# A change to a kernel

A Trainium2 kernel in raw Bass. Each change is traced through the code before it is run; then its result is given, and at the end why.

## The inputs

From the reference program:

~~~python
D_MODEL = 1024
BATCH = 1
SEQ = 256
DEPTH = 2
N_MIXERS = 2
N_EVEN = (DEPTH + 1) // 2
N_ODD = DEPTH // 2
NORM_EPS = 1e-6
RWKV_HEAD_DIM = 64
RWKV_HEADS = D_MODEL // RWKV_HEAD_DIM
LORA_DECAY = 64
LORA_AAA = 64
LORA_MV = 32
LORA_GATE = 160
LNX_EPS = 64e-5
N_SHIFT_MIX = 6
S5_GROUP = 16
S5_GROUPS = D_MODEL // S5_GROUP
S5_STATE = 64
S5_DT_MIN = 1e-3
S5_DT_MAX = 1e-1
S5_EIG_MAX = -1e-4
D_FF = 2816
N_EXPERTS = 8
TOP_K = 2
D_EXPERT = 3584
MOE_BLOCK = 256
kernel_name = 'rwkv7_s5_moe_hybrid'
~~~

The reference program's inputs, by name, type and shape:

~~~text
x: float32 [1, 256, 1024]
norm_mix: float32 [2, 1024]
norm_ffn: float32 [2, 1024]
final_norm: float32 [1024]
rwkv_mu: float32 [1, 6, 1024]
rwkv_w_rkv: float32 [1, 3, 1024, 1024]
rwkv_w0: float32 [1, 1024]
rwkv_w1: float32 [1, 1024, 64]
rwkv_w2: float32 [1, 64, 1024]
rwkv_a0: float32 [1, 1024]
rwkv_a1: float32 [1, 1024, 64]
rwkv_a2: float32 [1, 64, 1024]
rwkv_g1: float32 [1, 1024, 160]
rwkv_g2: float32 [1, 160, 1024]
rwkv_k_k: float32 [1, 1024]
rwkv_k_a: float32 [1, 1024]
rwkv_r_k: float32 [1, 16, 64]
rwkv_lnx_w: float32 [1, 1024]
rwkv_lnx_b: float32 [1, 1024]
rwkv_w_o: float32 [1, 1024, 1024]
rwkv_v0: float32 [0, 1024]
rwkv_v1: float32 [0, 1024, 32]
rwkv_v2: float32 [0, 32, 1024]
s5_lam_re: float32 [1, 64, 64]
s5_lam_im: float32 [1, 64, 64]
s5_log_step: float32 [1, 64]
s5_b_re: float32 [1, 64, 64, 16]
s5_b_im: float32 [1, 64, 64, 16]
s5_c_re: float32 [1, 64, 16, 64]
s5_c_im: float32 [1, 64, 16, 64]
s5_d: float32 [1, 1024]
s5_w_glu: float32 [1, 1024, 2048]
s5_b_glu: float32 [1, 2048]
ffn_gate: float32 [1, 1024, 2816]
ffn_up: float32 [1, 1024, 2816]
ffn_down: float32 [1, 2816, 1024]
moe_router: float32 [1, 1024, 8]
moe_gate: float32 [1, 8, 1024, 3584]
moe_up: float32 [1, 8, 1024, 3584]
moe_down: float32 [1, 8, 3584, 1024]
~~~

## The kernel

This version passes the check below. Parts that the changes do not touch are left out, as marked.

~~~python
from contextlib import ExitStack
import math
import numpy as np
import concourse.bass as bass
from concourse import mybir
F32 = mybir.dt.float32
I32 = mybir.dt.int32
U32 = mybir.dt.uint32
ALU = mybir.AluOpType
ACT = mybir.ActivationFunctionType
F32R = mybir.dt.float32r
AX_X = mybir.AxisListType.X
P = 128
D = 1024
T = 256
KC = D // P
HEADS, HD = 16, 64
FF, FE, NEXP = 2816, 3584, 8
STATES = 64
CH = 64
NORM_EPS, LNX_EPS = 1e-6, 64e-5
DECAY = math.exp(-0.5)
MAGIC = 1.5 * 2.0 ** 23
TWO_PI = 6.283185
# ... lines 25 to 31 stand in the diff
NQ = 4
CHUNKS = T // STEP
FM = FE // P
NP = FM // 2
PAIR_SLOT = (0, 1, 2, 3, 0, 1, 2, 0, 1, 2, 0, 1, 2, 3)
WIDE, NARROW = 3 * D, 2 * D
LEVELS = 6
PARAMS = ["mix0", "mix1", "ffn0", "ffn1", "final", "mu0", "mu1", "mu2", "mu3", "mu4", "mu5", "w0", "a0",
          "k_k", "k_a", "r_k", "ln_w", "ln_b", "s5_d", "glu_a", "glu_b"]
C_ID, C_ONE, C_HEAD, C_M2, C_EYE, C_LVL = 0, 128, 256, 384, 512, 576
# ... lines 42 to 48 left out
SUM = slice(32, 32 + HEADS)
# ... lines 50 to 71 left out
def build(nc, xT, prm_d, con_d, wsq, wffn, wglu, wmoe, lora1_d, lora2_d, s5p_d, s5b_d, s5c_d, rout_d, out_d):
    with ExitStack() as ctx:
        base = 16512
        usable = 229368
        def at(name, shape, dt, off_kb=None, off=None):
            o = base + (int(off_kb * 1024) if off is None else off)
            n = int(np.prod(shape[1:])) * 4
            assert o + n <= usable, (name, o, n)
            return nc.alloc_sbuf_tensor_at(name, shape, dt, offset=o)
        names = {}
        def S(name):
            if name not in names:
# ... lines 84 to 89 stand in the diff
        WLO = at("WLO", [P, 2, WIDE], F32R, 48)
        GLUW = at("GLUW", [P, NGLU, NARROW], F32, 8)
        HT = at("HT", [P, KC, T], F32, 72)
        CON = at("CON", [P, C_END], F32, 80)
        PRM = at("PRM", [P, len(PARAMS) * KC], F32, off=80 * 1024 + C_END * 4)
        NT_OFF = 80 * 1024 + C_END * 4 + len(PARAMS) * KC * 4
        NT = at("NT", [P, T], F32, off=NT_OFF)
        ROUT = at("ROUT", [P, KC, 8], F32, off=NT_OFF + T * 4)
        RG = (NT_OFF + T * 4 + KC * 8 * 4 + 1023) // 1024
# ... lines 99 to 101 left out
        VV = at("VV", [P, KC, T], F32, r(16))
        SG = at("SG", [P, KC, T], F32, r(24))
        AG = at("AG", [P, KC, T], F32, r(32))
        KK = at("KK", [P, KC, T], F32, r(40))
        CS = at("CS", [P, KC, T], F32, r(48))
        WD = at("WD", [P, KC, T], F32, r(56))
        XW = at("XW", [P, KC, T], F32, r(48))
        XA = at("XA", [P, KC, T], F32, r(56))
        XK = at("XK", [P, KC, T], F32, r(64))
# ... lines 111 to 116 stand in the diff
        LORA2 = at("LORA2", [P, 3, D], F32, 57)
        TL = at("TL", [P, T], F32, 69)
        NV = at("NV", [P, T], F32, 69)
        TG = at("TG", [P, 2, T], F32, 70)
        KSQ = at("KSQ", [P, KC, T], F32, r(88))
        KAM = at("KAM", [P, KC, T], F32, r(96))
        T3 = at("T3", [P, KC, T], F32, r(80))
        AR = at("AR", [P, KC, 2, 2, 2, CH], F32, r(64))
        WC = at("WC", [P, KC, 4], F32, off=r(116) * 1024)
# ... lines 126 to 131 left out
        PA = [at(f"PA{n}", [P, 2, 8, 2, CH], F32, o) for n, o in enumerate((48, r(104)))]
# ... lines 133 to 135 left out
        LT = [at(f"LT{n}", [P, NG, 8, CH], F32, r(o)) for n, o in enumerate((56, 16))]
# ... lines 137 to 145 left out
        BD = [at(f"BD{n}", [P, 2, 32, 16], F32, o) for n, o in enumerate((r(0), r(4), r(8)))]
        CD = [at(f"CD{n}", [P, 2, 32, 16], F32, r(o)) for n, o in enumerate((96, 100, 104, 108))]
        BCT = [at(f"BCT{n}", [P, 32, 16], F32, r(o)) for n, o in enumerate((12, 14))]
# ... lines 149 to 152 left out
        BBT = [at(f"BBT{n}", [P, 2, KC, P], F32, r(o)) for n, o in enumerate((80, 104, 96, 56))]
        TAP = [at(f"TAP{n}", [P, 4, STEP, 32], F32, off=80 * 1024 + o * 4) for n, o in enumerate((C_RST, C_M2))]
# ... lines 155 to 176 left out
        EXA = [at(f"EXA{n}", [P, 2, NARROW], F32, o) for n, o in enumerate((r(0), r(16), r(32), 0))]
        EXB = [at(f"EXB{n}", [P, 2, D], F32, o) for n, o in enumerate((r(48), r(100), 16, r(64)))]
        LOA = [at(f"LOA{n}", [P, 2, NARROW], F32R, o) for n, o in enumerate((r(0), r(16), r(32), 0))]
        LOB = [at(f"LOB{n}", [P, 2, D], F32R, o) for n, o in enumerate((r(48), r(100), 16, r(64)))]
        WH = at("WH", [P, 4, WIDE], F32R, 24)
# ... lines 182 to 185 left out
        XTOK = at("XTOK", [P, 2, D], F32, r(72))
# ... lines 187 to 190 left out
        OH = at("OH", [P, D], F32R, r(92))
        OL = at("OL", [P, D], F32R, r(96))
# ... lines 193 to 205 left out
        def prm(name, j=None):
            o = PARAMS.index(name) * KC
            if j is None:
                return PRM[:, o:o + KC].unsqueeze(2).to_broadcast([P, KC, T])
            return PRM[:, o + j:o + j + 1]
        def half(bank, h):
            return PS[:, bank, h * T:(h + 1) * T]
        def flat(ap):
            return ap.rearrange("p a b -> p (a b)")
        def item(n):
            return RING[:, n % NRING, :], S(f"f_in{n % NRING}"), 16 * (n // NRING + 1)
# ... lines 217 to 223 stand in the diff
            return S(f"m{part}_in{slot}"), (b * PAIR_SLOT.count(slot) + turn) * 16
        def slot_before(p):
            return max(x for x in range(p - NP, p) if PAIR_SLOT[x % NP] == PAIR_SLOT[p])
        def after(b, p):
            return (b, p) if p < NP else (b + 1, p - NP)
        ROUNDS = {4: (0, 0), 5: (0, 2), 6: (None, 0), 8: (1, 0), 9: (1, 2), 10: (2, 0), 11: (2, 2), 12: (3, 0), 13: (3, 2)}
        TURNED = (0, 6, 10, 14)
        Y_BANK = (4, 0, 1, 2)
        RG_AT = (None, 0, 2, 1)
        G_BANK = (5, 6, 7, 3)
        W_BANK = (6, 0, 1, 2)
        norm_sum = [half(7, 0)] * 3 + [half(0, 0)] * 2
        halves = (slice(0, KC // 2), slice(KC // 2, KC))
# ... lines 237 to 245 left out
        def _(sp):
            for n, h in enumerate(halves):
# ... lines 248 to 250 left out
            def load(n, src):
                dest, landed, _ = item(n)
                sp.dma_start(dest[:, 0:src.shape[1]], src).then_inc(landed, 16)
            for n in range(NRING):
# ... lines 255 to 259 left out
            for n in range(NRING, NSQ):
                sp.wait_ge(S("used"), n - NRING + 1)
                load(n, wsq[ORDER[n]])
            for t in range(NFFN):
                if t < 2:
                    sp.wait_ge(S("used"), 15)
                else:
                    sp.wait_ge(S("f_alo"), 2 * (t - 1))
                sp.dma_start(FRA[:, t % 2, :], wffn[t][:, 0:NARROW]).then_inc(S(f"fa_in{t % 2}"), 16)
                if t >= 2:
                    sp.wait_ge(S("f_blo"), t - 1)
                sp.dma_start(FRB[:, t % 2, :], wffn[t][:, NARROW:WIDE]).then_inc(S(f"fb_in{t % 2}"), 16)
            sp.wait_ge(S("used"), NSQ + NFFN)
            for t in range(NGLU):
                sp.dma_start(GLUW[:, t, :], wglu[t]).then_inc(glu_in(t)[0], 16)
            def load_a(b, p, ex):
                two = wmoe[bass.ds(ex * FM + 2 * p, 2)].rearrange("e p c -> p e c")
                sp.dma_start(EXA[PAIR_SLOT[p]][:, :, :], two[:, :, 0:NARROW]).then_inc(expert_in("a", b, 2 * p)[0], 16)
            def load_b(b, p, ex):
                two = wmoe[bass.ds(ex * FM + 2 * p, 2)].rearrange("e p c -> p e c")
                sp.dma_start(EXB[PAIR_SLOT[p]][:, :, :], two[:, :, NARROW:WIDE]).then_inc(expert_in("b", b, 2 * p)[0], 16)
            def load_block(b, ex, first=False):
                for p in range(NP + 1):
                    if p < NP:
                        if not first or slot_before(p) >= 0:
# ... lines 285 to 288 left out
                    if p > 0:
                        if not first or slot_before(p - 1) >= 0:
# ... lines 291 to 302 left out
            for n, h in enumerate(halves):
# ... lines 304 to 307 left out
        def _(act):
# ... lines 309 to 313 left out
            for n, h in enumerate(halves):
                act.wait_ge(S(f"x_in{n}"), 16)
                square(0, XX, h)
            root(0)
            def project_out(m, part, dest):
                act.wait_ge(S("used"), 4 * m + part + 1)
                act.activation(flat(dest[:, 2 * part:2 * part + 2, :]), PS[:, part % 2, :], ACT.Copy)\
                   .then_inc(S("sq_out"), 1)
            def sigmoids(dest, name, bank):
# ... lines 323 to 330 stand in the diff
            act.activation(TL[64:128, :], PS[64:128, 2, 0:T], ACT.Copy).then_inc(S("lora_act"), 1)
# ... lines 332 to 340 stand in the diff
            sigmoids(AG, "a0", 4)
            def decays(g):
                pair = slice(2 * g, 2 * g + 2)
                act.wait_ge(S("cs"), 2 * g + 2)
                act.activation(flat(WD[:, pair, :]), flat(CS[:, pair, :]), ACT.Exp, scale=-DECAY).then_inc(S("expd"), 1)
                act.activation(flat(SG[:, pair, :]), flat(SG[:, pair, :]), ACT.Exp, scale=-DECAY).then_inc(S("expd"), 1)
# ... lines 347 to 360 stand in the diff
            for g in range(NG):
                pair = slice(2 * g, 2 * g + 2)
                for n, dest in enumerate((VT, KT, BT)):
                    act.wait_ge(S("t_ps"), 4 * g + n + 1)
                    act.activation(dest[:, pair, :, :].rearrange("p a b c -> p (a b c)"), PS[:, 4 + n, :], ACT.Copy)\
                       .then_inc(S("t_sb"), 1)
                act.wait_ge(S("t_ps"), 4 * g + 4)
                act.activation(PA[g // 2][:, g % 2, :, 1, :], PS[:, 7, :].rearrange("p (a b) -> p a b", b=CH), ACT.Copy)\
                   .then_inc(S("t_sb"), 1)
            for g in range(NG):
                act.wait_ge(S("pv_ps"), g + 1)
                act.activation(PA[g // 2][:, g % 2, :, 0, :], PS[:, g % 2, :].rearrange("p (a b) -> p a b", b=CH), ACT.Copy)\
                   .then_inc(S("pv_sb"), 1)
            for m in range(4 * (LEVELS - 1)):
                act.wait_ge(S("y_ps"), m + 1)
                act.activation(flat(YS[:, m % 4]), PS[:, m % 2, :], ACT.Copy).then_inc(S("y_sb"), 1)
            for g in range(NG):
                act.wait_ge(S("ug_ps"), g + 1)
                act.activation(PA[g // 2][:, g % 2, 0:4, :, :].rearrange("p a b c -> p (a b c)"), PS[:, 0, :], ACT.Copy)\
                   .then_inc(S("ug_act"), 1)
            for c in range(3):
                act.wait_ge(S("c_ps"), c + 1)
                act.activation(flat(SS[:, c]), PS[:, 5 + c, :], ACT.Copy).then_inc(S("s_sb"), 1)
            for g in range(2):
                act.wait_ge(S("yt_ps"), g + 1)
                act.activation(flat(YY[:, 2 * g:2 * g + 2, :]), PS[:, Y_BANK[g], :], ACT.Copy).then_inc(S("yt_act"), 1)
            for g in range(NG):
                pair = slice(2 * g, 2 * g + 2)
# ... lines 389 to 392 left out
            def ffn_hi_a(t, h):
                if h == 0:
                    act.wait_ge(S(f"fa_in{t % 2}"), 16 * (t // 2 + 1))
                cols = slice(h * D, (h + 1) * D)
                act.activation(WHI[:, t % 2, cols], FRA[:, t % 2, cols], ACT.Copy).then_inc(S("f_ahi"), 1)
            def ffn_hi_b(t):
                act.wait_ge(S(f"fb_in{t % 2}"), 16 * (t // 2 + 1))
                act.activation(WHI[:, t % 2, NARROW:WIDE], FRB[:, t % 2, :], ACT.Copy).then_inc(S("f_bhi"), 1)
            for t in range(4):
                act.wait_ge(S("h_out"), t + 1)
                square(1, SQB, slice(2 * t, 2 * t + 2))
            act.wait_ge(S("used"), 16)
# ... lines 405 to 408 left out
            for n in range(4):
                pair = slice(2 * n, 2 * n + 2)
                act.wait_ge(S("n_out"), 8 + 2 * (n + 1))
                act.activation(flat(FH[:, pair, :]), flat(HNF[:, pair, :]), ACT.Copy).then_inc(S("f_hi"), 1)
# ... lines 413 to 421 left out
            def expand(dest, src, m, scale=1.0):
                for h in range(2):
                    own = slice(h * STATES, (h + 1) * STATES)
                    act.activation(dest[own, m, :, 16 * h:16 * h + 16], src[own, m, :, :], ACT.Copy, scale=scale)\
                       .then_inc(S("blk"), 1)
            def turned_back(k, n):
# ... lines 428 to 430 left out
                act.activation(flat(BBT[k][:, n // 2, n % 2 * 4:n % 2 * 4 + 4, :]), PS[:, 3, :], ACT.Copy).then_inc(S("bt_sb"), 1)
            def tap_back(n):
                act.wait_ge(S("bb"), 10)
                act.wait_ge(S("bt_ps"), 4 + n + 1)
                act.activation(TAP[n][:, :, :, :].rearrange("p a b c -> p (a b c)"), PS[:, 3, :], ACT.Copy).then_inc(S("bt_sb"), 1)
            def round_back(t, x):
                if t in ROUNDS:
                    k, n = ROUNDS[t]
                    if k is None:
# ... lines 440 to 442 left out
            def between(t):
# ... lines 444 to 452 left out
                if t in (2, 7, 8, 10):
                    dest, src, ready = {2: (0, 1, 2), 7: (1, 2, 12), 8: (2, 1, 14), 10: (1, 2, 16)}[t]
                    act.wait_ge(S("bb"), ready)
# ... lines 456 to 459 left out
                    for m in range(2):
                        expand(BK[dest], BD[src], m)
# ... lines 462 to 466 left out
                if t in (16, 20):
                    n = (16, 20).index(t)
                    part = slice(NQ * n, NQ * n + NQ)
                    act.wait_ge(S("table"), NQ * (n + 1))
                    for x in (SIN, COS):
                        act.activation(flat(x[:, part, :]), flat(x[:, part, :]), ACT.Sin, scale=TWO_PI).then_inc(S("trig"), 1)
            for t in range(NFFN):
                act.wait_ge(S("f_ps"), t + 1)
                act.activation(FSG[:, t % 2, :], half(t % 3, 0), ACT.Silu).then_inc(S("f_silu"), 1)
                round_back(t, 0)
                if t + 2 < NFFN:
                    ffn_hi_a(t + 2, 0)
                act.wait_ge(S("f_mul"), t + 1)
                act.activation(FHH[:, t % 2, :], FHF[:, t % 2, :], ACT.Copy).then_inc(S("f_hh"), 1)
                if t + 2 < NFFN:
                    ffn_hi_a(t + 2, 1)
                if t + 1 < NFFN:
                    if t >= 1:
                        act.wait_ge(S("used"), NSQ + t)
# ... lines 486 to 488 left out
            for n, h in enumerate(halves):
# ... lines 490 to 495 left out
            def hi_a(b, n):
                act.wait_ge(*expert_in("a", b, n))
                act.activation(WH[:, n % 4, 0:NARROW], EXA[PAIR_SLOT[n // 2]][:, n % 2, :], ACT.Copy).then_inc(S("m_ahi"), 1)
            def hi_b(b, n):
                act.wait_ge(*expert_in("b", b, n))
                act.activation(WH[:, n % 4, NARROW:WIDE], EXB[PAIR_SLOT[n // 2]][:, n % 2, :], ACT.Copy).then_inc(S("m_bhi"), 1)
            for t in range(NGLU):
                act.wait_ge(S("glu_used"), t + 1)
                act.activation(GSG[:, t % 4, :], half(4 + t % 4, 1), ACT.Sigmoid, bias=prm("glu_b", t)).then_inc(S("g_sig"), 1)
                if t < NGLU - 1:
                    act.wait_ge(S("h_out"), 6 + t + 1)
                    square(3, SQG, slice(t, t + 1))
# ... lines 508 to 516 left out
            for b in range(2):
                act.wait_ge(S("xt_ps"), b + 1)
                act.activation(XTOK[:, b, :], flat(PS[:, 1 + 3 * b:3 + 3 * b, :]), ACT.Copy, scale=RT[:, b, 13, 0:1])\
# ... lines 520 to 522 left out
            def gathered(b):
                act.wait_ge(S("xg_ps"), b + 2)
                act.activation(flat(XGH[:, :, :]), flat(PS[:, 5:7, :]), ACT.Copy).then_inc(S("xg_hi"), 1)
# ... lines 526 to 529 left out
            def turned(b, p):
                act.wait_ge(S("ht_ps"), b * NP + p + 1)
                act.activation(flat(MHH[:, :, :]), PS[:, 4, 0:2 * P], ACT.Copy).then_inc(S("m_hh"), 1)
            def step(b, p, first, last):
                fresh = first and p == 0
# ... lines 535 to 539 left out
                if p == 0 and not first:
                    act.wait_ge(S("m_used"), b * NP)
                    act.activation(OH[:, :], flat(PS[:, 2:4, :]), ACT.Copy, scale=GSL[:, 0:1]).then_inc(S("o_hi"), 1)
# ... lines 543 to 550 left out
                if p == 3:
                    act.wait_ge(S("selt_ps"), b + 1)
                    act.activation(SELT[:, :], PS[:, 7, 0:T], ACT.Copy).then_inc(S("selt"), 1)
            def steps(b, first, last):
                for p in range(NP):
                    step(b, p, first, last)
            act.wait_ge(S("xg_ps"), 1)
            act.activation(flat(XGH[:, halves[0], :]), PS[:, 5, :], ACT.Copy).then_inc(S("xg_hi"), 1)
            act.wait_ge(S("xg_ps"), 2)
            act.activation(flat(XGH[:, halves[1], :]), PS[:, 6, :], ACT.Copy).then_inc(S("xg_hi"), 1)
# ... lines 561 to 570 left out
            act.activation(OH[:, :], flat(PS[:, 2:4, :]), ACT.Copy, scale=GSL[:, 0:1]).then_inc(S("o_hi"), 1)
            for n, h in enumerate(halves):
# ... lines 573 to 576 left out
        def _(pe):
            def norm_part(n, sq, part, start, stop, per=1):
                pe.wait_ge(S("sq"), (0, 2, 6, 8, 15)[n] + part + 1)
                for k in range(part * per, part * per + per):
# ... lines 581 to 590 left out
            def products(outs, w, x, ready=None, first=0):
                for h, out in enumerate(outs):
                    for k in range(KC):
                        if ready and h == 0:
                            pe.wait_ge(S(ready), first + k + 1)
                        mm = pe.matmul(out, w[:, h * D + k * P:h * D + (k + 1) * P], x[:, k, :], start=k == 0, stop=k == KC - 1)
                return mm
            def project(m, part, x):
                t = 4 * m + part
                w, landed, value = item(t)
                pe.wait_ge(landed, value)
# ... lines 602 to 609 stand in the diff
                return mm
            def lora_out(rows, bank):
                for j in range(KC):
                    mm = pe.matmul(half(bank + j // 2, j % 2), LORA2[rows, 0, j * P:(j + 1) * P], TL[rows, :],
                                   start=True, stop=True)
                mm.then_inc(S("lora2_mm"), 1)
            for part in range(4):
                project(0, part, XK)
            pe.wait_ge(S("lora_in"), 32)
            pe.wait_ge(S("mixed"), 16)
            lora_in(XW, (0, 64), PS[0:64, 2, 0:T]).then_inc(S("lora_mm"), 1)
            pe.wait_ge(S("mixed"), 24)
            lora_in(XA, (64, 128), PS[64:128, 2, 0:T]).then_inc(S("lora_mm"), 1)
            pe.wait_ge(S("mixed"), 32)
            lora_in(XG, (128, 256), half(3, 0))
# ... lines 625 to 634 stand in the diff
                mm.then_inc(S(done), 1)
            def sums_of_heads(src, bank, done):
                for j in range(KC):
                    mm = pe.matmul(PS[SUM, bank, 0:T], CON[:, C_HSEL + 16 * j:C_HSEL + 16 * j + 16], src[:, j, :],
                                   start=j == 0, stop=j == KC - 1)
                mm.then_inc(S(done), 1)
            def spread(bank, done):
                for j in range(KC):
                    mm = pe.matmul(half(bank + j // 2, j % 2), LORA2[SUM, 2, j * P:(j + 1) * P], NV[SUM, :],
                                   start=True, stop=True)
                mm.then_inc(S(done), 1)
# ... lines 646 to 658 stand in the diff
            project(2, 2, XV)
            project(2, 3, XV)
            rows = (slice(0, CH), slice(CH, P))
            units = [(jj, c2, hh) for jj in range(2) for c2 in range(2) for hh in range(2)]
            def unit_of(jj, c, hh):
                return 4 * jj + c // 2 * 2 + hh
            def local_products(g):
                for n, src in enumerate((AG, KQ)):
                    if g > 0:
                        pe.wait_ge(S("m_sb"), 4 * (g - 1) + 2 * n + 2)
                    for jj in range(2):
                        for c2 in range(2):
                            for odd in range(2):
                                for hh in range(2):
                                    j, c = 2 * g + jj, 2 * c2 + odd
                                    cols = (2 * jj + c2) * P
                                    mm = pe.matmul(PS[rows[odd], 2 * n + hh, cols:cols + P], src[rows[hh], j, c * CH:(c + 1) * CH],
                                                   AR[rows[hh], j, c2, :, 1 - odd, :], start=True, stop=True)
                    mm.then_inc(S("m_ps"), 1)
            def by_token(g):
                for n, src in enumerate((VV, WD, SG)):
                    if g > 0:
                        pe.wait_ge(S("t_sb"), 4 * (g - 1) + n + 1)
                    for jj in range(2):
                        for c2 in range(2):
                            cols = (2 * jj + c2) * P
                            tr = pe.transpose(PS[:, 4 + n, cols:cols + P], src[:, 2 * g + jj, c2 * P:(c2 + 1) * P], ident)
# ... lines 686 to 688 left out
                for jj in range(2):
                    for c2 in range(2):
                        cols = (2 * jj + c2) * P
                        tr = pe.transpose(PS[:, 7, cols:cols + P], flat(AR[:, 2 * g + jj, c2, 0, :, :]), ident)
# ... lines 693 to 758 left out
            def into_states(g):
# ... lines 760 to 764 left out
                for c in range(3):
                    tok, c2 = rows[c % 2], c // 2
                    for jj in range(2):
                        for hh in range(2):
                            j, n, hc = 2 * g + jj, unit_of(jj, c, hh), slice(hh * HD, (hh + 1) * HD)
# ... lines 770 to 779 left out
                for jj in range(2):
                    for c in (1, 2, 3):
                        for hh in range(2):
# ... lines 783 to 786 left out
                            cols = P + (jj if c == 2 else 2 * jj + c // 2) * CH
                            mm = pe.matmul(PS[rows[hh], bank, cols:cols + CH], ug[tok, g % 2, n, 1, :], MB[tok, 1, g, n, :],
# ... lines 789 to 799 left out
            def own_outputs(g, odd):
# ... lines 801 to 811 left out
                for jj in range(2):
                    for c2 in range(2):
                        for hh in range(2):
                            j, c = 2 * g + jj, 2 * c2 + odd
                            n, tok, hc = unit_of(jj, c, hh), rows[odd], slice(hh * HD, (hh + 1) * HD)
# ... lines 817 to 822 left out
            def gates(g):
# ... lines 824 to 827 left out
                for j in (2 * g, 2 * g + 1):
                    out = half(bank, j % 2)
# ... lines 830 to 845 left out
            pe.wait_ge(S("sq_out"), 12)
# ... lines 847 to 884 left out
            def sums_of_pair(g):
                pe.wait_ge(*((S("yt_act"), g + 1) if g < 2 else (S("yt_dve"), g - 1)))
                for j in (2 * g, 2 * g + 1):
                    mm = pe.matmul(half(Y_BANK[g], j % 2), head_ones, YY[:, j, :], start=True, stop=True)
# ... lines 889 to 896 left out
            def spread_pair(g):
                for j in (2 * g, 2 * g + 1):
                    mm = pe.matmul(half(Y_BANK[g], j % 2), LORA2[SUM, 2, j * P:(j + 1) * P], NV[SUM, :], start=True, stop=True)
# ... lines 900 to 910 left out
            for t in range(12, 16):
                w, landed, value = item(t)
                pe.wait_ge(landed, value)
                for h in range(2):
                    for k in range(KC):
# ... lines 916 to 919 left out
                        mm = pe.matmul(half(W_BANK[t - 12], h), w[:, h * D + k * P:h * D + (k + 1) * P], T1[:, k, :],
                                       start=k == 0, stop=k == KC - 1)
                mm.then_inc(S("used"), 1)
# ... lines 923 to 925 left out
            def three(out, w, first, xh, xl, k_count, start, stop, pairs=False):
                mm = None
                for k in range(k_count):
                    if pairs and k % 2 == 0:
                        pe.wait_ge(S("f_lo"), k // 2 + 1)
                    cols = slice(first + k * P, first + (k + 1) * P)
                    wh, wl = WHI[:, w, cols], WLO[:, w, cols]
                    for n, (a, b) in enumerate(((wh, xh(k)), (wh, xl(k)), (wl, xh(k)))):
# ... lines 934 to 936 left out
            def ffn_gate_up(t):
# ... lines 938 to 940 left out
                for h in range(2):
                    if t == 0 and h == 1:
                        pe.wait_ge(S("f_alo"), 2)
                    mm = three(half(t % 3, h), t % 2, h * D, lambda k: FH[:, k, :], lambda k: FL[:, k, :], KC, True, True,
                               t == 0 and h == 0)
                mm.then_inc(S("f_ps"), 1)
            def ffn_down(t):
                pe.wait_ge(S("f_blo"), t + 1)
                pe.wait_ge(S("f_hl"), t + 1)
                for n in range(KC):
                    mm = three(half(4 + n // 2, n % 2), t % 2, NARROW + n * P, lambda k: FHH[:, t % 2, :],
                               lambda k: FHL[:, t % 2, :], 1, t == 0 and n % 2 == 0, True)
                mm.then_inc(S("used"), 1)
            def turn_round(k, n):
# ... lines 955 to 958 left out
                for c in range(4):
                    first = 4 * (n % 2 * 4 + c)
                    tr = pe.transpose(PS[:, 3, c * P:(c + 1) * P], flat(BK[(0, 1, 2, 1)[k]][:, n // 2, first:first + 4, :]), ident)
# ... lines 962 to 972 left out
            def prepare(t, x):
                if t in ROUNDS:
                    k, n = ROUNDS[t]
                    if k is None:
# ... lines 977 to 979 left out
            for t in range(NFFN):
# ... lines 981 to 985 left out
            ffn_down(NFFN - 1)
# ... lines 987 to 989 left out
            strip = lambda q: slice(32 * q, 32 * q + 32)
            def drive(part):
                for cc in range(4):
                    c = 4 * part + cc
                    if part == 0 or cc == 0:
                        pe.wait_ge(S("n_out"), 16 + (c + 1 if part == 0 else KC))
                    for m in range(2):
                        for i in range(STEP):
                            for q in range(NQ):
                                first = m * T + cc * CHUNKS
                                mm = pe.matmul(PS[:, 4 * part + q, first:first + CHUNKS], BBT[STEP - 1 - i][strip(q), m, c, :],
# ... lines 1001 to 1004 left out
            def taps(part):
                for c in range(4 * part, 4 * part + 4):
# ... lines 1007 to 1013 left out
            def read_out(part):
                pe.wait_ge(S("s_prod"), 16 * (part + 1))
                for cc in range(4):
                    c = 4 * part + cc
# ... lines 1018 to 1025 left out
            def glu_part(t, chunks, first):
                for h in range(2):
                    for k in chunks:
                        if t == 0 and h == 0:
                            pe.wait_ge(S("s_y"), k // 2 + 1)
                        mm = pe.matmul(half(4 + t % 4, h), GLUW[:, t, h * D + k * P:h * D + (k + 1) * P], HN[:, k, :],
                                       start=first and h == 0 and k == chunks[0], stop=k == KC - 1, skip_group_check=True)
# ... lines 1033 to 1091 left out
            def gate_up(b, p, turn_of=None):
                pe.wait_ge(S("m_alo"), b * FM + 2 * p + 2)
                for k in range(KC):
# ... lines 1095 to 1098 left out
                    cols = slice(k * T, (k + 1) * T)
                    hi, lo = WH[:, 2 * (p % 2):2 * (p % 2) + 2, cols], LOA[PAIR_SLOT[p]][:, :, cols]
                    for m, (x, w) in enumerate(((XGH, hi), (XGH, lo), (XGL, hi))):
# ... lines 1102 to 1108 left out
            def down(b, p):
                pe.wait_ge(S("m_blo"), b * FM + 2 * p + 2)
                pe.wait_ge(S("m_hl"), b * NP + p + 1)
                for e in range(2):
                    for c in range(2):
                        cols = slice(c * 512, (c + 1) * 512)
                        hi, lo = WH[:, (2 * p + e) % 4, NARROW + c * 512:NARROW + (c + 1) * 512], LOB[PAIR_SLOT[p % NP]][:, e, cols]
                        for m, (x, w) in enumerate(((MHH, hi), (MHH, lo), (MHL, hi))):
# ... lines 1117 to 1136 left out
            def scatter(blocks, part):
                pe.wait_ge(S("o_lo"), blocks)
                if part == 1:
                    pe.wait_ge(S("h_moe"), 2 * blocks + 1)
                for n in range(4 * part, 4 * part + 4):
                    out = half(5 + n // 2 % 2, n % 2)
# ... lines 1143 to 1145 left out
            def block(b, first, last):
                pe.wait_ge(S("xg_lo"), 1 if first else b + 2)
                for p in range(NP):
                    if p > 0:
                        gate_up(b, p, (b, p - 1))
                        if p == 1 and not first:
                            scatter(b, 0)
                        down(b, p - 1)
                        if p == 1 and not first:
                            scatter(b, 1)
                    elif first:
# ... lines 1157 to 1162 left out
                    if p == NP - 2 and not last:
                        if not first:
# ... lines 1165 to 1183 left out
        def _(dve):
# ... lines 1185 to 1187 left out
            def norm(n, gain, dest, between=None, behind=None):
                dve.wait_ge(S("n_sum"), n + 1)
                ts(NT[:, :], norm_sum[n], 1.0 / D, NORM_EPS, ALU.mult, ALU.add).then_inc(S("n_var"), 1)
# ... lines 1191 to 1194 left out
                for j in range(KC):
                    stt(dest[:, j, :], HT[:, j, :], prm(gain, j), NT[:, :], ALU.mult, ALU.mult).then_inc(S("n_out"), 1)
# ... lines 1197 to 1206 left out
            for n, h in enumerate(halves):
                dve.wait_ge(S("n_out"), 4 * n + 4)
                tt(XX[:, h, :], HNP[:, h, 0:T], HNP[:, h, 1:T + 1], ALU.subtract).then_inc(S("xx"), 1)
            def mix(m, dest):
                for j in range(KC):
                    if m == 1 and j % 4 == 0:
                        dve.wait_ge(S("xx"), j // 4 + 1)
                    stt(dest[:, j, :], XX[:, j, :], prm(f"mu{m}", j), HNP[:, j, 1:T + 1], ALU.mult, ALU.add)\
                        .then_inc(S("mixed"), 1)
            def states(g):
                pair = slice(2 * g, 2 * g + 2)
# ... lines 1218 to 1223 left out
            def gated(g):
                pair = slice(2 * g, 2 * g + 2)
                gate = PS[:, G_BANK[g], :].rearrange("p (u t) -> p u t", u=2)
                dve.wait_ge(S("gate_ps"), (2, 3, 4, 1)[g])
                gain = PRM[:, PARAMS.index("ln_w") * KC + 2 * g:PARAMS.index("ln_w") * KC + 2 * g + 2]
                tt(GG[:, pair, :], gate, gain.unsqueeze(2).to_broadcast([P, 2, T]), ALU.mult).then_inc(S("gated"), 1)
                tt(T3[:, pair, :], T3[:, pair, :], gate, ALU.mult).then_inc(S("gated"), 1)
            mix(1, XK)
            mix(3, XW)
            mix(4, XA)
# ... lines 1234 to 1242 stand in the diff
                pair = slice(2 * g, 2 * g + 2)
                dve.tensor_tensor_scan(flat(CS[:, pair, :]), CON[:, C_RST:C_RST + 512], flat(SG[:, pair, :]), 0.0,
# ... lines 1245 to 1250 stand in the diff
            link(stt(flat(KQ[:, :, :]), flat(KAM[:, :, :]), 1.0, flat(KQ[:, :, :]), ALU.add, ALU.mult))
            dve.wait_ge(S("kk_ps"), 1)
# ... lines 1253 to 1261 stand in the diff
            link(tt(flat(AG[:, :, :]), flat(AG[:, :, :]), flat(KK[:, :, :]), ALU.mult))
            dve.wait_ge(S("rk"), 8)
            by_chunk = "p u (c t) -> p (u c) t"
            for g in range(NG):
                pair = slice(2 * g, 2 * g + 2)
                tokens = lambda x: x[:, pair, :].rearrange(by_chunk, t=CH)
                own = lambda x, odd: x[:, pair, :].rearrange("p u (c e t) -> p u c e t", e=2, t=CH)[:, :, :, odd, :]
                last = WC[:, pair, :].rearrange("p u c -> p (u c)").unsqueeze(2).to_broadcast([P, 8, CH])
                dve.wait_ge(S("expd"), 3 * g + 3)
# ... lines 1271 to 1280 left out
            dve.wait_ge(S("kk_ps"), 3)
            dve.wait_ge(S("sq_out"), 12)
# ... lines 1283 to 1286 left out
            dve.wait_ge(S("used"), 12)
            for g in range(NG):
                for n, dest in enumerate((MB, MK)):
                    dve.wait_ge(S("m_ps"), 2 * g + n + 1)
                    for hh in range(2):
                        tt(dest[:, :, g, hh::2, :].rearrange("p k u t -> p u k t"),
# ... lines 1293 to 1306 left out
            for g in range(NG):
                pair = slice(2 * g, 2 * g + 2)
# ... lines 1309 to 1320 left out
            for g in range(NG):
                pair = slice(2 * g, 2 * g + 2)
# ... lines 1323 to 1327 left out
            def scaled(g):
                pair = slice(2 * g, 2 * g + 2)
# ... lines 1330 to 1340 left out
            for g in range(NG):
                pair = slice(2 * g, 2 * g + 2)
# ... lines 1343 to 1347 left out
            for t in range(4):
                dve.wait_ge(S("used"), 12 + t + 1)
                tt(flat(HT[:, 2 * t:2 * t + 2, :]), flat(HT[:, 2 * t:2 * t + 2, :]), PS[:, W_BANK[t], :], ALU.add).then_inc(S("h_out"), 1)
            dve.wait_ge(S("h_out"), 4)
            def ffn_lo_a(t, h):
                dve.wait_ge(S("f_ahi"), 2 * t + h + 1)
                cols = slice(h * D, (h + 1) * D)
                tt(WLO[:, t % 2, cols], FRA[:, t % 2, cols], WHI[:, t % 2, cols].bitcast(F32), ALU.subtract)\
                    .then_inc(S("f_alo"), 1)
            def ffn_lo_b(t):
                dve.wait_ge(S("f_bhi"), t + 1)
                tt(WLO[:, t % 2, NARROW:WIDE], FRB[:, t % 2, :], WHI[:, t % 2, NARROW:WIDE].bitcast(F32), ALU.subtract)\
                    .then_inc(S("f_blo"), 1)
            def input_low(n):
                pair = slice(2 * n, 2 * n + 2)
                dve.wait_ge(S("f_hi"), n + 1)
                tt(flat(FL[:, pair, :]), flat(HNF[:, pair, :]), flat(FH[:, pair, :]).bitcast(F32), ALU.subtract).then_inc(S("f_lo"), 1)
            norm(1, "ffn0", HNF[:, :, :], lambda: ffn_lo_a(0, 0), input_low)
# ... lines 1366 to 1375 left out
            link(ts(q(9), q(3), MAGIC, MAGIC, ALU.add, ALU.subtract))
            tt(q(8), q(3), q(9), ALU.subtract).then_inc(S("p_dve"), 1)
            def parameters():
# ... lines 1379 to 1387 left out
                link(tt(q(14), q(14), q(11), ALU.subtract))
# ... lines 1389 to 1403 left out
                link(tt(q(15), q(15), q(14), ALU.subtract))
# ... lines 1405 to 1408 left out
            def complex_by(dest, src, c_re, c_im):
                u, w = BCT
                for m, op in ((0, ALU.subtract), (1, ALU.add)):
# ... lines 1412 to 1414 left out
                    tt(u[:, :, :], src[:, m], coef(c_re), ALU.mult)
                    link(tt(w[:, :, :], src[:, 1 - m], coef(c_im), ALU.mult))
                    tt(dest[:, m], u[:, :, :], w[:, :, :], op).then_inc(S("bb"), 1)
            def table(n):
                sin, cos = SIN[:, n, :], COS[:, n, :]
                tiles = [(slice(cc * CHUNKS, (cc + 1) * CHUNKS), 16 * (n // NQ) + 4 * cc + n % NQ) for cc in range(4)]
# ... lines 1421 to 1423 left out
                link(ts(cos, cos, MAGIC, None, ALU.subtract))
                for own, j in tiles:
                    stt(SIN[:, n, own], tok, S5T[:, 8, j:j + 1], COS[:, n, own], ALU.mult, ALU.subtract).then_inc(S("t_sin"), 1)
                dve.wait_ge(S("t_sin"), 4 * n + 4)
                link(ts(cos, sin, 0.25, MAGIC, ALU.add, ALU.add))
                link(ts(cos, cos, MAGIC, 0.25, ALU.subtract, ALU.subtract))
                tt(cos, sin, cos, ALU.subtract).then_inc(S("table"), 1)
                dve.wait_ge(S("table"), n + 1)
            def prepare(t):
# ... lines 1433 to 1460 left out
                elif t == 19:
                    dve.wait_ge(S("bt_ps"), 18)
                    for part in range(2):
                        own = MAG[:, NQ * part:NQ * part + NQ, :].rearrange("p q (c n) -> p q c n", c=4)
                        mag = S5T[:, 20, 16 * part:16 * part + 16].rearrange("p (c q) -> p q c", q=NQ)
# ... lines 1466 to 1469 left out
            for t in range(NFFN):
                dve.wait_ge(S("f_silu"), t + 1)
                tt(FHF[:, t % 2, :], FSG[:, t % 2, :], half(t % 3, 1), ALU.mult).then_inc(S("f_mul"), 1)
                if t + 2 < NFFN:
                    ffn_lo_a(t + 2, 0)
                dve.wait_ge(S("f_hh"), t + 1)
                tt(FHL[:, t % 2, :], FHF[:, t % 2, :], FHH[:, t % 2, :].bitcast(F32), ALU.subtract).then_inc(S("f_hl"), 1)
                if t + 2 < NFFN:
                    ffn_lo_a(t + 2, 1)
                if t + 1 < NFFN:
                    ffn_lo_b(t + 1)
                prepare(t)
            dve.wait_ge(S("used"), NSQ + NFFN)
            for n, h in enumerate(halves):
# ... lines 1484 to 1494 left out
            def rotate(n):
# ... lines 1496 to 1499 left out
                tt(SA[:, v, 1, :], SA[:, v, 1, :], SB_[:, v, 0, :], ALU.subtract).then_inc(S("s_rot"), 1)
# ... lines 1501 to 1517 left out
            def lo_a(b, n):
                dve.wait_ge(S("m_ahi"), b * FM + n + 1)
                slot = PAIR_SLOT[n // 2]
                tt(LOA[slot][:, n % 2, :], EXA[slot][:, n % 2, :], WH[:, n % 4, 0:NARROW].bitcast(F32), ALU.subtract)\
                    .then_inc(S("m_alo"), 1)
            def lo_b(b, n):
                dve.wait_ge(S("m_bhi"), b * FM + n + 1)
                slot = PAIR_SLOT[n // 2]
                tt(LOB[slot][:, n % 2, :], EXB[slot][:, n % 2, :], WH[:, n % 4, NARROW:WIDE].bitcast(F32), ALU.subtract)\
                    .then_inc(S("m_blo"), 1)
            for t in range(NGLU):
                dve.wait_ge(S("g_sig"), t + 1)
                stt(GHF[:, t % 4, :], half(4 + t % 4, 0), prm("glu_a", t), GSG[:, t % 4, :], ALU.add, ALU.mult).then_inc(S("g_mul"), 1)
# ... lines 1531 to 1549 left out
            ts(both(12, 1), PS[:, 3, 0:2].rearrange("p (b e) -> p b e", b=2), 1.0 / D, NORM_EPS, ALU.mult, ALU.add)\
# ... lines 1551 to 1559 left out
            link(tt(both(6, 1), RT[:, :, 1, 1:2], both(1, 1), ALU.subtract))
# ... lines 1561 to 1603 left out
            def turned(b, p):
                dve.wait_ge(S("m_hh"), b * NP + p + 1)
                tt(flat(MHL[:, :, :]), PS[:, 4, 0:2 * P], flat(MHH[:, :, :]).bitcast(F32), ALU.subtract).then_inc(S("m_hl"), 1)
            def gathered(b):
                dve.wait_ge(S("xg_hi"), b + 2)
                tt(flat(XGL[:, :, :]), flat(PS[:, 5:7, :]), flat(XGH[:, :, :]).bitcast(F32), ALU.subtract).then_inc(S("xg_lo"), 1)
            def out_low(blocks):
                dve.wait_ge(S("o_hi"), blocks)
                stt(OL[:, :], flat(PS[:, 2:4, :]), GSL[:, 0:1], OH[:, :].bitcast(F32), ALU.mult, ALU.subtract)\
                    .then_inc(S("o_lo"), 1)
            def add(blocks, part):
                h = halves[part]
                dve.wait_ge(S("scat_ps"), 2 * blocks + 1 + part)
                tt(flat(HT[:, h, :]), flat(HT[:, h, :]), flat(PS[:, 5:7, :]), ALU.add).then_inc(S("h_moe"), 1)
            def step(b, p, first, last):
# ... lines 1619 to 1621 left out
                if p == 1 and not first:
# ... lines 1623 to 1626 left out
                if p == 0 and not first:
                    out_low(b)
                if p == 1 and not first:
# ... lines 1630 to 1645 left out
            def steps(b, first, last):
                for p in range(NP):
                    step(b, p, first, last)
                    if p == 5 and first:
# ... lines 1650 to 1652 left out
            tt(flat(XGL[:, halves[0], :]), PS[:, 5, :], flat(XGH[:, halves[0], :]).bitcast(F32), ALU.subtract)\
                .then_inc(S("xg_lo"), 1)
            dve.wait_ge(S("xg_hi"), 2)
            tt(flat(XGL[:, halves[1], :]), PS[:, 6, :], flat(XGH[:, halves[1], :]).bitcast(F32), ALU.subtract)\
# ... lines 1657 to 1672 left out
        def _(pool):
# ... lines 1674 to 1677 left out
            pool.wait_ge(S("used"), 12)
# ... lines 1679 to 1697 left out
            pool.wait_ge(S("used"), NSQ)
# ... lines 1699 to 1701 left out
            pool.wait_ge(S("used"), NSQ + NFFN)
            for n in range(2 * NQ):
# ... lines 1704 to 1712 left out
                tt(PQ[:, q, 0, :], SPC[:, 0, :], SPS[:, 1, :], ALU.subtract).then_inc(S("s_prod"), 1)
                tt(PQ[:, q, 1, :], SPS[:, 0, :], SPC[:, 1, :], ALU.add).then_inc(S("s_prod"), 1)
def kernel(**inputs):
# ... lines 1716 to 1719 left out
    vectors = [g["norm_mix"][0], g["norm_mix"][1], g["norm_ffn"][0], g["norm_ffn"][1], g["final_norm"],
               *g["rwkv_mu"][0], g["rwkv_w0"][0], g["rwkv_a0"][0], g["rwkv_k_k"][0], g["rwkv_k_a"][0],
               g["rwkv_r_k"][0].reshape(D), g["rwkv_lnx_w"][0], g["rwkv_lnx_b"][0], g["s5_d"][0],
               g["s5_b_glu"][0][:D], g["s5_b_glu"][0][D:]]
    def columns(w):
        return w.reshape(KC, P, -1, P).transpose(2, 1, 0, 3).reshape(-1, P, KC * P)
    def ffn_items(gate, up, down):
        return np.concatenate([columns(gate), columns(up), down.reshape(-1, P, D)], axis=2)
    def expert_items(gate, up, down):
        pair = np.stack([columns(gate).reshape(-1, P, KC, P), columns(up).reshape(-1, P, KC, P)], axis=3)
        return np.concatenate([pair.reshape(-1, P, 2 * D), down.reshape(-1, P, D)], axis=2)
# ... lines 1731 to 1733 left out
    lora2 = np.zeros((P, 3, D), np.float32)
    lora2[0:64, 0], lora2[64:128, 0] = g["rwkv_w2"][0], g["rwkv_a2"][0]
    lora2[:, 1], lora2[0:32, 2] = g["rwkv_g2"][0][0:P], g["rwkv_g2"][0][P:]
    lora2[SUM, 2] = np.arange(HEADS)[:, None] == np.arange(D)[None, :] // HD
# ... lines 1738 to 1741 left out
    arrays = {
# ... lines 1743 to 1745 left out
        "wsq": rkvo.reshape(NSQ, 2, P, D).transpose(0, 2, 1, 3).reshape(NSQ, P, 2 * D),
# ... lines 1747 to 1764 left out
    return np.ascontiguousarray(got.transpose(2, 1, 0).reshape(1, T, D))
~~~

## The check

Each version is built for the chip and then run in the instruction-level simulator with its race detector on. The run must end, and the outputs must be finite and agree with the reference within bounds. A version can fail by a data race, a semaphore race, a deadlock, NaN or inf, wrong values, a read of memory that it has not written, or a refusal by the build. The simulator fills memory that was never written with NaN and refuses most reads of bytes that still belong to an earlier tile.

## Change 1, to the kernel above

~~~diff
--- before.py
+++ after.py
@@ -25,7 +25,8 @@
 NSQ = 16
 NFFN = FF // P
 NGLU = 8
-NRING = 6
+NRING = 4
+SPLIT = (4, 5, 6, 7, 8, 9)
 ORDER = (4, 5, 6, 7, 0, 1, 2, 3, *range(8, 16))
 NG = 4
 STEP = 4
@@ -84,6 +85,8 @@
                 names[name] = ctx.enter_context(nc.semaphore(name))
             return names[name]
         RING = at("RING", [P, NRING, NARROW], F32, 0)
+        RLO = at("RLO", [P, NRING, NARROW], F32R, 0)
+        RHI = at("RHI", [P, 2, NARROW], F32R, 32)
         FRA = at("FRA", [P, 2, NARROW], F32, 0)
         FRB = at("FRB", [P, 2, D], F32, 16)
         WHI = at("WHI", [P, 2, WIDE], F32R, 24)
@@ -111,6 +114,10 @@
         XR = at("XR", [P, KC, T], F32, r(72))
         XG = at("XG", [P, KC, T], F32, r(80))
         XV = at("XV", [P, KC, T], F32, r(105))
+        XRH = at("XRH", [P, KC, T], F32R, r(64))
+        XRL = at("XRL", [P, KC, T], F32R, r(72))
+        XVH = at("XVH", [P, KC, T], F32R, r(88))
+        XVL = at("XVL", [P, KC, T], F32R, r(96))
         XX = at("XX", [P, KC, T], F32, r(88))
         HNP = at("HNP", [P, KC, T + 1], F32, r(96))
         LORA1 = at("LORA1", [P, KC, 288], F32, 48)
@@ -217,7 +224,7 @@
         def glu_in(t):
             if t < NRING:
                 return S(f"f_in{t}"), 16 * (len(range(t, NSQ, NRING)) + 1)
-            return S(f"fa_in{t - NRING}"), 16 * (NFFN // 2 + 1)
+            return S(f"fa_in{t % 2}"), 16 * (NFFN // 2 + (t - NRING) // 2 + 1)
         def expert_in(part, b, n):
             slot = PAIR_SLOT[n // 2]
             turn = PAIR_SLOT[:n // 2].count(slot) + 1
@@ -323,8 +330,23 @@
                 for j in range(KC):
                     act.activation(dest[:, j, :], half(bank + j // 2, j % 2), ACT.Sigmoid, bias=prm(name, j))\
                        .then_inc(S("sig"), 1)
+            def weight_high(n):
+                t = SPLIT[n]
+                w, landed, value = item(t)
+                act.wait_ge(landed, value)
+                if n >= 2:
+                    act.wait_ge(S("used"), SPLIT[n - 2] + 1)
+                for h in range(2):
+                    cols = slice(h * D, (h + 1) * D)
+                    act.activation(RHI[:, n % 2, cols], w[:, cols], ACT.Copy).then_inc(S("w_hi"), 1)
+            def input_high(dest, src, ready):
+                act.wait_ge(S("mixed"), ready)
+                for h in halves:
+                    act.activation(flat(dest[:, h, :]), flat(src[:, h, :]), ACT.Copy).then_inc(S("x_hi"), 1)
             for part in range(4):
                 project_out(0, part, KQ)
+            input_high(XRH, XR, 40)
+            weight_high(0)
             act.wait_ge(S("lora_mm"), 1)
             act.activation(TL[0:64, :], PS[0:64, 2, 0:T], ACT.Tanh).then_inc(S("lora_act"), 1)
             act.wait_ge(S("lora_mm"), 2)
@@ -332,9 +354,11 @@
             act.wait_ge(S("lora_mm"), 3)
             act.activation(TG[:, 0, :], half(3, 0), ACT.Sigmoid).then_inc(S("lora_act"), 1)
             act.activation(TG[0:32, 1, :], PS[0:32, 3, T:2 * T], ACT.Sigmoid).then_inc(S("lora_act"), 1)
+            weight_high(1)
             act.wait_ge(S("lora2_mm"), 1)
             sigmoids(SG, "w0", 4)
             project_out(1, 0, RR)
+            weight_high(2)
             act.wait_ge(S("kk"), 1)
             act.activation(flat(KSQ[:, :, :]), flat(KK[:, :, :]), ACT.Square).then_inc(S("kk_act"), 1)
             act.wait_ge(S("lora2_mm"), 2)
@@ -347,14 +371,19 @@
                 act.wait_ge(S("expd"), 3 * g + 2)
                 act.activation(flat(CS[:, pair, :]), flat(CS[:, pair, :]), ACT.Exp, scale=DECAY).then_inc(S("expd"), 1)
             project_out(1, 1, RR)
+            weight_high(3)
             for g in range(2):
                 decays(g)
             act.wait_ge(S("kk"), 2)
             act.activation(NV[SUM, :], NV[SUM, :], ACT.Sqrt).then_inc(S("kk_act"), 1)
+            act.wait_ge(S("kk_ps"), 1)
+            input_high(XVH, XV, 48)
             project_out(1, 2, RR)
+            weight_high(4)
             for g in range(2, 4):
                 decays(g)
             project_out(1, 3, RR)
+            weight_high(5)
             for part in range(4):
                 project_out(2, part, VV)
             act.wait_ge(S("used"), 12)
@@ -602,8 +631,22 @@
                 if t >= 2:
                     pe.wait_ge(S("sq_out"), t - 1)
                 first = {0: 0, 1: 32, 2: 40}[m]
-                products((half(part % 2, 0), half(part % 2, 1)), w, x, "mixed" if part == 0 else None, first)\
+                products((half(part % 2, 0), half(part % 2, 1)), w, x, "mixed" if t == 0 else None, first)\
                     .then_inc(S("used"), 1)
+            def project_split(n, xh, xl, input_at=None):
+                t = SPLIT[n]
+                if t >= 2:
+                    pe.wait_ge(S("sq_out"), t - 1)
+                for h in range(2):
+                    pe.wait_ge(S("w_lo"), 2 * n + h + 1)
+                    for k in range(KC):
+                        if input_at is not None and h == 0 and k % 4 == 0:
+                            pe.wait_ge(S("x_lo"), input_at + k // 4 + 1)
+                        cols = slice(h * D + k * P, h * D + (k + 1) * P)
+                        hi, lo = RHI[:, n % 2, cols], RLO[:, t % NRING, cols]
+                        for m, (w, x) in enumerate(((hi, xh), (lo, xh), (hi, xl))):
+                            mm = pe.matmul(half(t % 2, h), w, x[:, k, :], start=k == 0 and m == 0, stop=k == KC - 1 and m == 2)
+                mm.then_inc(S("used"), 1)
             def lora_in(x, cols, out):
                 for k in range(KC):
                     mm = pe.matmul(out, LORA1[:, k, cols[0]:cols[1]], x[:, k, :], start=k == 0, stop=k == KC - 1)
@@ -625,10 +668,10 @@
             lora_in(XG, (256, 288), PS[0:32, 3, T:2 * T]).then_inc(S("lora_mm"), 1)
             pe.wait_ge(S("lora_act"), 2)
             lora_out(slice(0, 64), 4)
-            project(1, 0, XR)
+            project_split(0, XRH, XRL, 0)
             pe.wait_ge(S("sig"), 8)
             lora_out(slice(64, 128), 4)
-            project(1, 1, XR)
+            project_split(1, XRH, XRL)
             def head_sums(src, bank, done):
                 for j in range(KC):
                     mm = pe.matmul(half(bank + j // 2, j % 2), head_ones, src[:, j, :], start=True, stop=True)
@@ -646,13 +689,13 @@
             pe.wait_ge(S("tables_in"), 16)
             pe.wait_ge(S("kk_act"), 1)
             sums_of_heads(KSQ, 2, "kk_ps")
-            project(1, 2, XR)
+            project_split(2, XRH, XRL)
             pe.wait_ge(S("sig"), 16)
             pe.wait_ge(S("kk"), 3)
             spread(4, "kk_ps")
-            project(1, 3, XR)
-            project(2, 0, XV)
-            project(2, 1, XV)
+            project_split(3, XRH, XRL)
+            project_split(4, XVH, XVL, 2)
+            project_split(5, XVH, XVL)
             pe.wait_ge(S("rk"), 8)
             pe.wait_ge(S("kk"), 4)
             head_sums(T3, 4, "kk_ps")
@@ -1234,9 +1277,24 @@
             mix(5, XG)
             mix(0, XR)
             mix(2, XV)
+            def weight_low(n):
+                t = SPLIT[n]
+                for h in range(2):
+                    cols = slice(h * D, (h + 1) * D)
+                    dve.wait_ge(S("w_hi"), 2 * n + h + 1)
+                    tt(RLO[:, t % NRING, cols], RING[:, t % NRING, cols], RHI[:, n % 2, cols].bitcast(F32), ALU.subtract)\
+                        .then_inc(S("w_lo"), 1)
+            def input_low(dest, src, high, first):
+                for n, h in enumerate(halves):
+                    dve.wait_ge(S("x_hi"), first + n + 1)
+                    tt(flat(dest[:, h, :]), flat(src[:, h, :]), flat(high[:, h, :]).bitcast(F32), ALU.subtract)\
+                        .then_inc(S("x_lo"), 1)
             dve.wait_ge(S("mixed"), 48)
             dve.wait_ge(S("sq_out"), 4)
             tt(KK[:, :, :], KQ[:, :, :], prm("k_k"), ALU.mult).then_inc(S("kk"), 1)
+            input_low(XRL, XR, XRH, 0)
+            weight_low(0)
+            weight_low(1)
             dve.wait_ge(S("tables_in"), 16)
             dve.wait_ge(S("sig"), 8)
             for g in range(NG):
@@ -1245,6 +1303,7 @@
                                        ALU.mult, ALU.add).then_inc(S("cs"), 1)
                 dve.wait_ge(S("cs"), 2 * g + 1)
                 tt(flat(SG[:, pair, :]), flat(CS[:, pair, :]), flat(SG[:, pair, :]), ALU.subtract).then_inc(S("cs"), 1)
+            weight_low(2)
             dve.wait_ge(S("sig"), 16)
             link(stt(KAM[:, :, :], AG[:, :, :], -1.0, prm("k_a"), ALU.add, ALU.mult))
             dve.wait_ge(S("kk"), 1)
@@ -1253,9 +1312,13 @@
             ts(NV[SUM, :], PS[SUM, 2, 0:T], 1e-24, None, ALU.max).then_inc(S("kk"), 1)
             dve.wait_ge(S("kk_act"), 2)
             dve.reciprocal(NV[SUM, :], NV[SUM, :]).then_inc(S("kk"), 1)
+            weight_low(3)
+            input_low(XVL, XV, XVH, 2)
             dve.wait_ge(S("kk_ps"), 2)
             tt(flat(KK[:, :, :]), flat(KK[:, :, :]), banks4, ALU.mult).then_inc(S("kk"), 1)
+            weight_low(4)
             dve.wait_ge(S("sq_out"), 8)
+            weight_low(5)
             for j in range(KC):
                 stt(T3[:, j, :], RR[:, j, :], prm("r_k", j), KQ[:, j, :], ALU.mult, ALU.mult).then_inc(S("rk"), 1)
             dve.wait_ge(S("kk"), 4)
~~~

### Trace

1. The hunks in order.
 - Constants: NRING 6→4, and new SPLIT=(4..9).
 - Buffers: RLO over RING (0–32 KiB), RHI at 32–48 KiB, XRH r(64), XRL r(72), XVH r(88), XVL r(96).
 - `glu_in`: for t ≥ NRING the semaphore becomes `fa_in{t % 2}` with a new value.
 - ScalarE: `weight_high` and `input_high` with their calls (w_hi, x_hi).
 - PE: `project_split` replaces `project` for items 4..9 (w_lo, x_lo, banks 0/1), and the "mixed" wait is kept only for t == 0.
 - VectorE: `weight_low` and `input_low` with their calls.

2. Ring with four slots. `load(n, ...)` for n = 4..15 waits `used` ≥ n-3, so item 4 reuses slot 0 after `used` 1, item 9 reuses slot 1 after 6, and item 15 reuses slot 3 after 12. `item(4)` gives f_in0 at 32 and `item(15)` gives f_in3 at 64. Each slot's next load is issued only after PE finished the previous item, which itself waited for its landing (directly, or through w_hi and w_lo), so one load per f_in semaphore is in flight. Items 12..15 occupy slots 0..3 under either NRING, so `sp.wait_ge(S("used"), 15)` before FRA/FRB (0–24 KiB) still covers slots 0..2. The printed `act.wait_ge(S("used"), 16)` covers slot 3 for the ScalarE work after it. The body of the first load loop (lines 255–259) is left out.

3. RLO over RING, in place. `tt(RLO[...], RING[...], RHI...)` reads and writes the same elements, after `w_hi` 2n+h+1, so ScalarE's read of that half is complete. PE reads only after `w_lo` 2n+h+1. The refill of that slot follows `used`. RHI's two slots are guarded by `used` SPLIT[n-2]+1: n=2 waits 5, n=3 waits 6, n=5 waits 8. WHI (24–48 KiB) comes much later. Ordered.

4. Input halves. Can XRH at r(64) overwrite XK too soon? `project_out(0, 3, KQ)` waits `used` 4, after which PE has read all of XK. XRL sits on XR: VectorE waits x_hi 1, then 2, and each half is elementwise in place; PE no longer reads XR. AR (r(64)–r(80)) is written after VectorE's `sq_out` 8, which follows `used` 8, the last read of XRH/XRL.

5. XVH at r(88) covers KSQ and XX. ScalarE's new `act.wait_ge(S("kk_ps"), 1)` follows PE's read of KSQ, and `mixed` 48 follows the last read of XX. XVL at r(96) covers KAM and HNP. KAM's last printed reader is the linked `stt` into KQ, earlier on VectorE, and HNP's VectorE reads end by mixed 48. x_hi counts: XR gives 1, 2 and XV gives 3, 4; `input_low(XVL, XV, XVH, 2)` waits 3, 4; PE's `input_at` 2 waits x_lo 3, 4. Counts agree. Tenants in left-out lines cannot be checked.

6. Could the new waits form a cycle?
 - Start: PE's split 0 (t=4) needs sq_out 3, w_lo 1..2 and x_lo 1..2. VectorE gives them after mixed 48, sq_out 4, x_hi and w_hi 1..2, which ScalarE issues before lora_mm.
 - `weight_low(1)` needs w_hi 4, which follows lora_act; PE's three lora_in products precede split 0. Free.
 - Middle: split 2 (t=6) needs sq_out 5, from `project_out(1, 0)`, and w_lo 6. `weight_high(2)` needs used 5. Split 3 needs kk 3, which needs kk_act 2; ScalarE's Sqrt stands after `weight_high(3)`, needing used 6. Free.
 - End: `weight_low(4)` needs w_hi 10, after used 7. VectorE's `sq_out` 8 needs used 8 (split 3, w_lo 8, already issued). Then `weight_low(5)` needs w_hi 12, after used 8. Split 5 needs sq_out 8.
 - project(2,2) needs sq_out 9, from used 9. No cycle appears.

7. Matmul operands. Each new product pairs F32R with F32R: RHI or RLO with XRH, XRL, XVH or XVL. They are written by ScalarE or VectorE under those F32R names. The group starts at k=0, m=0 for each half of a bank. The second half's start clears the first half's bits only after that group is finished; the Trainium skill's PSUM page says bits are cleared, not data. Banks 0/1 are guarded by sq_out t-1. Sound.

8. The removed `mixed` waits: projects 2,2 and 2,3 read XV directly, but PE already waited x_lo 4, which VectorE produces after mixed 48. The VectorE name `input_low` is redefined later for the FFN; the two early calls come before that. Sound.

9. `glu_in`, by hand. For t = 0..3: f_in{t}, four ring loads, so the fifth gives 80. Correct. For t ≥ 4: NFFN = 22 puts 11 loads on each fa_in, 176.
 - t=4: fa_in0, 16·(11+0+1) = 192.
 - t=5: fa_in1, 192.
 - t=6: fa_in0, 208.
 - t=7: fa_in1, 208.
 The old code gave t=6 and t=7 one semaphore each, with no sharing among the GLU loads.

10. Does anything order load 6 behind load 4? The issuing loop is `sp.wait_ge(S("used"), NSQ + NFFN)` and then, for all eight t, `sp.dma_start(GLUW[:, t, :], wglu[t]).then_inc(glu_in(t)[0], 16)`, with no wait between. So t=4 and t=6 are in flight together on fa_in0, and t=5 and t=7 on fa_in1. The Trainium skill's DMA page says completion is not FIFO per issuing engine, and that with two DMAs on one semaphore a wait can pass on the later one's increments before the earlier one has landed; it asks for one semaphore per transfer in flight. A wait for fa_in0 ≥ 192 can thus be met by load 6's increments while GLUW[:, 4, :] is still missing.

11. Could a different wait hide this? Ring loads use one semaphore per slot with `used` between, and from t = 2 the FFN loads wait f_alo 2(t-1) for FRA and f_blo t-1 for FRB, so neither shares in flight. A first wait at 208 would cover both loads, but `glu_in(4)` returns 192. The line consuming that pair for t ≥ 4 is left out; the function returns a per-t value, so a per-t wait is what it is built for. If that wait is passed early, `glu_part` reads GLUW too soon.

12. Weighing. The split projections, the new aliases and the wait order hold in the printed lines. The fault is in the GLU loads: with NRING 4, items 4/6 and 5/7 share a semaphore while unordered, so the waits at 192 can be met by the wrong increments. The forecast is that the race detector reports a semaphore race on fa_in0 or fa_in1. The remaining doubt lies in left-out lines.

Verdict before the run: it fails with a semaphore race (chance of passing: 17 in 100).

### Result

The version failed with a semaphore race.

~~~text
SemaphoreRace: PE (I-8437) waits for semaphore $111 fa_in0 >= 192, which can be met by SP (I-322) (incremented it to 192) and also by SP (I-324) (incremented it to 208): on hardware the wait may pass after either.
~~~

## Trying a fix

Steps 9 and 10 found this fault. SP's I-322 and I-324 are the GLU loads t=4 and t=6, raising fa_in0 to 192 and 208; PE's I-8437 is the wait at 192. Loads in flight together need separate semaphores: fb_in0 and fb_in1 can take t=6 and t=7.

~~~diff
--- before.py
+++ after.py
@@ -225,5 +225,5 @@
             if t < NRING:
                 return S(f"f_in{t}"), 16 * (len(range(t, NSQ, NRING)) + 1)
-            return S(f"fa_in{t % 2}"), 16 * (NFFN // 2 + (t - NRING) // 2 + 1)
+            return S(f"f{'ab'[(t - NRING) // 2]}_in{t % 2}"), 16 * (NFFN // 2 + 1)
         def expert_in(part, b, n):
             slot = PAIR_SLOT[n // 2]
~~~

Loads 4 to 7 now use fa_in0, fa_in1, fb_in0 and fb_in1, one GLU load each. Each of these carries 11 FFN loads, 176, so every wait is at 192. The last FFN waits precede `used` at NSQ + NFFN, behind which the GLU loads stand. No semaphore is added. A left-out user of fb_in0 or fb_in1, or a second fault in the split projections, is the remaining risk; both seem less likely than a pass. Chance of passing: 86 in 100.

The patched version passed the check.

The run confirms that each GLU load from t = 4 to 7 can be waited for at 192 on its own semaphore, and that nothing else stops the program in the simulator; the patched version was not run on a chip. The patch cures the fault and gives up no overlap: the eight GLU loads still go out with no wait between them, and the split projections stay as the change made them. The try's sentence that loads in flight together need separate semaphores is stricter than the rule: a first wait at 208, which counts loads 4 and 6 together, would also be sound, but it would hold back the use of load 4 until load 6 had landed, and likewise at 208 on fa_in1 for loads 5 and 7.

## Why change 1 failed

The rule comes from the Trainium skill's DMA page: the engines of a DMA finish independently and each adds 1, so 16 increments may be a mix of two loads in flight on one semaphore. Before the change `NRING = 6` put t = 4 and 5 on f_in4 and f_in5, and t = 6 and 7 on fa_in0 and fa_in1. On a chip. By that page the wait could pass before GLUW[:, 4, :] had landed; not run.

The trace in hindsight. The forecast was right. Step 10 decided it, on step 9's arithmetic. Step 2's "one load per f_in semaphore is in flight" holds for the ring, and the GLU loads on f_in0 to f_in3 are also single, at 80. Step 6 miscounts: before split 0 PE makes four `lora_in` calls, with three increments of lora_mm, not three products; the order it argues from still holds. Step 11 rested on left-out lines for the consuming wait; the result settles that PE waits for 192. Step 5 left tenants in left-out lines open, and step 2 the first load loop; the pass of the patched version settles both for the simulator only, along with the no-cycle finding of step 6.

To carry over. When a change shrinks the set of semaphores that a burst of DMAs is spread over, list for each DMA its semaphore. Where two loads share one, check each wait on it: a load that the wait does not count must be ordered after the wait, or after the increments that the wait counts. If it is ordered after neither, the wait races, however correct the counted values are; separate semaphores, or one wait for the total of both loads, avoid that.
